# A change to a kernel

A Trainium2 kernel in Tile. Each change is traced through the code before it is run; then its result is given, and at the end why.

## The inputs

From the reference program:

~~~python
D_MODEL = 1024
BATCH = 1
SEQ = 512
DEPTH = 1
GRID_W = 64
CTX_LEN = 256
EPS = 1e-6
RET_HEADS = 4
RET_QK_DIM = 128
RET_V_DIM = 256
RET_QK_WIDTH = RET_HEADS * RET_QK_DIM
RET_V_WIDTH = RET_HEADS * RET_V_DIM
RET_CHUNK = 128
ROPE_BASE = 10000.0
HY_WIDTH = 512
HY_SHORT = 3
HY_POS_DIM = 33
HY_BANDS = (HY_POS_DIM - 1) // 2
HY_FFN = 64
HY_DECAY_TARGET = 1e-2
HY_FAST_PCT = 0.3
HY_SLOW_PCT = 1.5
N_GROUPS = 4
EXPERTS_PER_GROUP = 8
N_EXPERTS = N_GROUPS * EXPERTS_PER_GROUP
TOP_K = 2
EXPERT_HIDDEN = 512
MOE_BLOCK = 128
IN_WIDTH = 2 * RET_QK_WIDTH + 2 * RET_V_WIDTH + 3 * HY_WIDTH + 2 * D_MODEL
IN_SPLITS = (RET_QK_WIDTH, 2 * RET_QK_WIDTH, 2 * RET_QK_WIDTH + RET_V_WIDTH, 2 * RET_QK_WIDTH + 2 * RET_V_WIDTH, 2 * RET_QK_WIDTH + 2 * RET_V_WIDTH + 3 * HY_WIDTH, 2 * RET_QK_WIDTH + 2 * RET_V_WIDTH + 3 * HY_WIDTH + D_MODEL)
kernel_name = 'hybrid_retention_hyena_hmoe_dit'
~~~

The reference program's inputs, by name, type and shape:

~~~text
x: float32 [1, 512, 1024]
c: float32 [1, 1024]
ctx: float32 [1, 256, 1024]
c_ctx: float32 [1024]
ada_w: float32 [1, 1024, 6144]
ada_b: float32 [1, 6144]
norm1_g: float32 [1, 1024]
norm2_g: float32 [1, 1024]
w_in: float32 [1, 1024, 6656]
b_in: float32 [1, 6656]
ret_decay_logit: float32 [1, 2, 4]
ret_w_o: float32 [1, 1024, 1024]
hy_conv_w: float32 [1, 3, 1536]
hy_conv_b: float32 [1, 1536]
hy_ffn_w1: float32 [1, 33, 64]
hy_ffn_b1: float32 [1, 64]
hy_ffn_freq: float32 [1, 64]
hy_ffn_w2: float32 [1, 64, 64]
hy_ffn_b2: float32 [1, 64]
hy_ffn_w3: float32 [1, 64, 1024]
hy_skip: float32 [1, 512]
hy_w_o: float32 [1, 512, 1024]
w_out: float32 [1, 1024, 1024]
router_group_w: float32 [1, 1024, 4]
router_group_b: float32 [1, 4]
router_expert_w: float32 [1, 1024, 32]
router_expert_b: float32 [1, 32]
expert_w1: float32 [1, 32, 1024, 512]
expert_w3: float32 [1, 32, 1024, 512]
expert_w2: float32 [1, 32, 512, 1024]
final_norm_g: float32 [1024]
~~~

## The kernel

This version passes the check below. Parts that the changes do not touch are left out, as marked.

~~~python
import math
from contextlib import ExitStack
import numpy as np
import concourse.bass as bass
import concourse.tile as tile
from concourse import mybir
from concourse._compat import with_exitstack
F32 = mybir.dt.float32
F32R = mybir.dt.float32r
I32 = mybir.dt.int32
AF = mybir.ActivationFunctionType
ALU = mybir.AluOpType
AX = mybir.AxisListType
PSUM = bass.MemoryType.PSUM
EPS = 1e-6
TWO_PI = 2.0 * math.pi
MAGIC = float(1.5 * 2 ** 23)
PI_HI = 6.28125
PI_MID = float(np.float32(TWO_PI - PI_HI))
PI_LO = float(np.float32(TWO_PI - PI_HI - float(np.float32(TWO_PI - PI_HI))))
PI_IN = 3.1415925
# ... lines 22 to 29 stand in the diff
    b = a.astype(np.float32).view(np.uint32).astype(np.uint64)
    b = ((b + 0x7FF + ((b >> 12) & 1)) >> 12 << 12).astype(np.uint32)
    h = b.view(np.float32)
    return h, (a - h).astype(np.float32)
def _constants():
    f = np.float32
# ... lines 36 to 56 left out
    S = -np.sin(np.outer(m, th))
# ... lines 58 to 72 left out
def _qk_perm():
    a = np.concatenate([np.arange(32), 64 + np.arange(32)])
    out = []
    for h in range(0, 4, 2):
        for off in (0, 32):
            for hh in (h, h + 1):
                out.append(hh * 128 + a + off)
    return np.concatenate(out)
def prep(inp):
    g = {k: np.asarray(v) for k, v in inp.items()}
    d = dict(_constants())
    pt = lambda a, n: np.ascontiguousarray(a.reshape(n, 128).T)
# ... lines 85 to 95 stand in the diff
    cols[512:1024] = 512 + perm
    qk = np.concatenate([cols[0:256], cols[512:768], cols[256:512], cols[768:1024]])
    cols[:1024] = qk
    w = g["w_in"][0][:, cols]
    d["w_in"] = np.ascontiguousarray(w.reshape(8, 128, 13, 512).transpose(2, 1, 0, 3))
    b = g["b_in"][0]
    kh = np.empty((128, 4), np.float32)
    a = np.concatenate([np.arange(32), 64 + np.arange(32), 32 + np.arange(32), 96 + np.arange(32)])
    for h in range(4):
        kh[:, h] = b[512 + h * 128 + a]
    d["pp"] = np.ascontiguousarray(np.concatenate([
        np.stack([g["c"][0].reshape(8, 128).T, g["c_ctx"].reshape(8, 128).T], 2).reshape(128, 16),
# ... lines 108 to 114 stand in the diff
    d["ret_w_o"] = r8(g["ret_w_o"][0])
    d["hy_w_o"] = r8(g["hy_w_o"][0])
    d["w_out"] = r8(g["w_out"][0])
    fp = np.zeros((64, 1667), np.float32)
    fp[:33, 0:512] = d.pop("feats")
    fp[:33, 512:576] = g["hy_ffn_w1"][0]
    fp[:, 576:640] = g["hy_ffn_w2"][0]
# ... lines 122 to 130 stand in the diff
    d["w2"] = np.ascontiguousarray(g["expert_w2"][0].reshape(32, 4, 128, 1024).transpose(0, 2, 1, 3))
    return d
@with_exitstack
def body(es: ExitStack, tc: tile.TileContext, d, out, dump=None):
    nc = tc.nc
    V, A, T, G, S = nc.vector, nc.scalar, nc.tensor, nc.gpsimd, nc.sync
    if dump is None:
        dump = lambda n, ap: None
    def bc(src, n=128):
        return bass.AP(tensor=src.tensor, offset=src.offset,
                       ap=[[0, n]] + [list(a) for a in src.ap[1:]])
    if ORDER:
        es.enter_context(tc.manual_schedule(engines=set(
            [mybir.EngineType.PE, mybir.EngineType.SP, mybir.EngineType.Pool][:ORDER])))
    cst = es.enter_context(tc.tile_pool(name="cst", bufs=1, side="left"))
    ps = es.enter_context(tc.tile_pool(name="ps", bufs=8, space=PSUM))
    def bank(name, tag="x"):
        return ps.tile([128, 512], F32, name=name, tag=tag, bufs=4)
    def f(t):
        return t.bitcast(F32)
    def split(h, l, src):
        A.copy(h, src)
        V.tensor_tensor(out=l, in0=src, in1=f(h), op=ALU.subtract)
    def mm3(o, w, x, start, stop):
        T.matmul(o, w[0], x[0], start=start, stop=False)
        T.matmul(o, w[0], x[1], start=False, stop=False)
        T.matmul(o, w[1], x[0], start=False, stop=stop)
    ident = cst.tile([128, 128], F32, name="ident")
    G.memset(ident, 0.0)
    G.affine_select(out=ident, in_=ident, compare_op=ALU.not_equal, fill=1.0, base=0,
                    pattern=[[1, 128]], channel_multiplier=-1)
    flip = cst.tile([128, 128], F32, name="flip")
    G.memset(flip, 0.0)
    G.affine_select(out=flip, in_=flip, compare_op=ALU.not_equal, fill=1.0, base=-127,
                    pattern=[[1, 128]], channel_multiplier=1)
    ones = cst.tile([128, 128], F32, name="ones")
    G.memset(ones, 1.0)
# ... lines 168 to 175 stand in the diff
    pw = t1.enter_context(tc.tile_pool(name="pw", bufs=1, side="left"))
    t1b = ExitStack()
    sm = t1b.enter_context(tc.tile_pool(name="sm", bufs=1, side="right"))
    pb = t1b.enter_context(tc.tile_pool(name="pb", bufs=1, side="right"))
    def wide(name, shape=(128, 1024), dt=F32):
        return pa.tile(list(shape), dt, name=name, tag="a", bufs=NA)
    def ring(name, shape=(128, 1024), dt=F32):
        return pb.tile(list(shape), dt, name=name, tag="c", bufs=NC)
    def slot(name, shape=(128, 512), dt=F32):
        return pb.tile(list(shape), dt, name=name, tag="s", bufs=NB)
    def pair(name, shape=(128, 512)):
        return slot(name + "H", shape, F32R), slot(name + "L", shape, F32R)
    def wide_pair(name, alloc=wide):
        t = alloc(name, (128, 2, 512), F32R)
        return t[:, 0, :], t[:, 1, :]
    def run(gen):
        for _ in gen:
            pass
    def weave(bulk, *chains):
        for _ in bulk:
            for c in chains:
                next(c, None)
    def seq(*gens):
        for g in gens:
            yield from g
# ... lines 201 to 212 stand in the diff
    ups = [sm.tile([128, 514], F32, name="up%d" % i) for i in range(2)]
# ... lines 214 to 221 stand in the diff
        V.tensor_tensor(out=tmp, in0=tmp, in1=ss, op=ALU.mult)
        V.tensor_scalar(out=tmp, in0=tmp, scalar1=-0.5, scalar2=1.5, op0=ALU.mult, op1=ALU.add)
        V.tensor_tensor(out=rs, in0=rs, in1=tmp, op=ALU.mult)
# ... lines 225 to 234 stand in the diff
                w = alloc()
                S.dma_start(w, d["ada_w"][r, :, k, 1024 * hf:1024 * hf + 1024])
                for q in range(2):
                    j = 2 * hf + q
                    T.matmul(p[32 * j:32 * j + 32, :], scT[:, k, :], w[:, 512 * q:512 * q + 512],
# ... lines 240 to 254 stand in the diff
        q = slot("snum")[0:n]
        V.tensor_scalar(out=q, in0=a, scalar1=1.0 / TWO_PI, scalar2=MAGIC, op0=ALU.mult, op1=ALU.add)
        V.tensor_scalar(out=q, in0=q, scalar1=-MAGIC, scalar2=None, op0=ALU.add)
        for cpart in (PI_HI, PI_MID, PI_LO):
            V.scalar_tensor_tensor(out=a, in0=q, scalar=-cpart, in1=a, op0=ALU.mult, op1=ALU.add)
        V.tensor_scalar(out=a, in0=a, scalar1=PI_IN, scalar2=-PI_IN, op0=ALU.min, op1=ALU.max)
        A.activation(dst, a, AF.Sin)
    fsd = [[None] * 4, [None] * 4]
    def filter_steps(fw3, tpos):
# ... lines 264 to 272 left out
        for c in range(4):
            half = []
            for s in range(2):
# ... lines 276 to 282 left out
                junk = slot("fjunk")
                A.activation(junk, win, AF.Abs, accum_out=l1)
                rl = sm.tile([128, 1], F32, name="rl", tag="rl", bufs=4)
# ... lines 286 to 299 left out
    def spectrum_steps():
        for s in range(2):
            fT = []
            for blk in range(4):
# ... lines 304 to 306 left out
                hl = wide("fT", (128, 2, 512), F32R)
# ... lines 308 to 375 left out
    z, vv, x0, ab, ys, yT = [], [], [], [[], []], [], [None] * 4
    def hyena_steps():
# ... lines 378 to 387 left out
        for q in range(4):
# ... lines 389 to 391 left out
            hl = pair("ab")
# ... lines 393 to 396 left out
        for kt in range(4):
            cf = ring("cf", (128, 2, 2, 2, 128), F32R)
            G.dma_start(cf.rearrange("p a b c e -> p (a b c e)"), d["dft_f"][kt])
            X = []
# ... lines 401 to 406 left out
            for s in range(2):
# ... lines 408 to 412 left out
                hl = wide_pair("y")
# ... lines 414 to 437 left out
        for c in range(4):
            p = bank("yc")
            for q in range(4):
                T.transpose(p[:, 128 * q:128 * q + 128], yT[q][:, 128 * c:128 * c + 128], ident if q > 1 else flip)
            V.scalar_tensor_tensor(out=z[c], in0=z[c], scalar=skip[:, c:c + 1], in1=p, op0=ALU.mult, op1=ALU.add)
            V.tensor_tensor(out=z[c], in0=z[c], in1=x0[c], op=ALU.mult)
            dump("hy%d" % c, z[c])
            yield
    def modulate(xt, r, n, alloc, dst):
        for k in range(8):
# ... lines 448 to 455 stand in the diff
        la, lb, lc, ld = (sm.tile([128, 8], F32, name="ls%d" % i) for i in range(4))
        A.activation(la, dec, AF.Abs)
        A.activation(la, la, AF.Exp, scale=-1.0)
        V.tensor_scalar(out=lb, in0=la, scalar1=2.0, scalar2=None, op0=ALU.add)
        V.reciprocal(lb, lb)
        V.tensor_tensor(out=la, in0=la, in1=lb, op=ALU.mult)
        V.tensor_tensor(out=lb, in0=la, in1=la, op=ALU.mult)
# ... lines 463 to 466 left out
        V.tensor_tensor(out=lc, in0=lc, in1=la, op=ALU.mult)
        V.tensor_scalar(out=ld, in0=dec, scalar1=0.0, scalar2=None, op0=ALU.min)
        V.scalar_tensor_tensor(out=lg, in0=lc, scalar=-2.0, in1=ld, op0=ALU.mult, op1=ALU.add)
# ... lines 470 to 472 left out
    def decay_tables(h, alloc):
        lf, lbk = lg[:, h:h + 1], lg[:, 4 + h:5 + h]
        a, b, c = wide("dla")[:, 0:896], ring("dlt")[:, 0:896], alloc("dca")[:, 0:896]
        V.tensor_scalar(out=a, in0=tt, scalar1=0.0, scalar2=lf, op0=ALU.max, op1=ALU.mult)
        V.tensor_scalar(out=b, in0=tt, scalar1=0.0, scalar2=lbk, op0=ALU.min, op1=ALU.mult)
        V.tensor_tensor(out=a, in0=a, in1=b, op=ALU.subtract)
        A.activation(a, a, AF.Exp)
        ts = tt[:, 256:896]
        V.tensor_scalar(out=c[:, 0:640], in0=ts, scalar1=256.0, scalar2=lf, op0=ALU.add, op1=ALU.mult)
        V.tensor_scalar(out=b[:, 0:640], in0=ts, scalar1=-512.0, scalar2=lbk, op0=ALU.add, op1=ALU.mult)
        A.activation(c[:, 0:640], c[:, 0:640], AF.Exp)
        A.activation(b[:, 0:640], b[:, 0:640], AF.Exp, scale=-1.0)
        V.tensor_tensor(out=c[:, 0:640], in0=c[:, 0:640], in1=b[:, 0:640], op=ALU.add)
        tables[h] = (a, c)
    hcT, kcT = [], []
    def context_steps():
# ... lines 489 to 493 left out
        for t in range(2):
            xs = tiles[t]
            rs = rms_col(sm, xs, wide("junk"), "cx")
# ... lines 497 to 514 left out
    def context_keys():
        kcp = [bank("kc", "acc") for _ in range(2)]
        def use(k, h, l):
            for t in range(2):
                ts = slice(128 * t, 128 * t + 128)
# ... lines 520 to 551 left out
        A.activation(a, oA, AF.Identity, bias=b_pt[:, i:i + 1])
        A.activation(b, oB, AF.Identity, bias=b_pt[:, i + 1:i + 2])
        t = [slot("rt") for n in range(2)]
        u = [slot("ru") for n in range(2)]
        V.tensor_tensor(out=t[0], in0=a, in1=cos, op=ALU.mult)
        V.tensor_tensor(out=t[1], in0=b, in1=sin, op=ALU.mult)
        V.tensor_tensor(out=u[0], in0=a, in1=sin, op=ALU.mult)
        V.tensor_tensor(out=u[1], in0=b, in1=cos, op=ALU.mult)
        heads = []
        for s, full in ((0, a), (1, b)):
# ... lines 562 to 568 left out
    scale = 128.0 ** -0.5
# ... lines 570 to 606 left out
    def retention_steps(pr, dca):
        (qh, kh), vs = qks[pr], vss[pr]
        fin = []
        for s in range(2):
# ... lines 611 to 613 left out
            def scores(j):
# ... lines 615 to 623 left out
                tmp = slot("pt")
# ... lines 625 to 641 left out
            osb, sq = [], []
# ... lines 643 to 671 left out
    def gate_ret(gi):
        for i in range(4 * gi, 4 * gi + 4):
            V.tensor_tensor(out=on[i], in0=on[i], in1=sgs[i], op=ALU.mult)
            dump("ret%d" % i, on[i])
            sgs[i] = None
    xnT = [wide("xnT", (128, 2, 512)) for _ in range(4)]
    fpk = wide("fpk")[0:64, 0:643]
    fw3 = wide("fw3")[0:64]
# ... lines 680 to 686 stand in the diff
    for i in range(4):
        S.dma_start(xnT[i], d["xT"][i])
# ... lines 689 to 726 stand in the diff
    weave(conv_group(1, z), spec)
    weave(conv_group(2, vv), spec, context_steps_ := context_steps())
    run(spec)
    run(context_steps_)
    log_decay()
    hyst = hyena_steps()
    weave(conv_group(0, x0), hyst)
# ... lines 734 to 744 left out
    decay_tables(0, wide)
    r0 = retention_steps(0, wide)
    weave(g_group(0), r0)
    weave(g_group(1), r0)
    run(r0)
    gate_ret(0)
    run(qk_group(1))
# ... lines 752 to 788 stand in the diff
        mr, mh = [], []
        def sig(dst, col):
            def evac(o):
                for m in range(4):
                    t = slot("sig")
                    A.activation(t, o[m], AF.Sigmoid, bias=b_pt[:, col + m:col + m + 1])
                    dst.append(t)
# ... lines 796 to 799 left out
        def ev_r(o):
            for m in range(4):
# ... lines 802 to 804 left out
                hl = wide_pair("mixed")
# ... lines 806 to 825 left out
    weave(ro, rest)
    gr, gh, ho, ro = merge_group(1)
    weave(gr, rest)
    weave(gh, rest)
    run(rest)
    run(ho)
# ... lines 832 to 841 stand in the diff
    plan = []
    for p_ in range(16):
        for kc in range(2):
            for wt in ("w1", "w3"):
                for e in range(2):
                    plan.append(d[wt][2 * p_ + e, :, 4 * kc:4 * kc + 4, :].rearrange("p a b -> p (a b)"))
        for kc in range(2):
            for e in range(2):
                plan.append(d["w2"][2 * p_ + e, :, 2 * kc:2 * kc + 2, :].rearrange("p a b -> p (a b)"))
    ready = []
    issued = [0]
    def ahead(n):
        while issued[0] < min(n, len(plan)):
            i = issued[0] % (NR + NR2)
            w = rings[i >= NR].tile([128, 2048], F32, name="ew", tag="ew")
# ... lines 857 to 1014 stand in the diff
        res.extend((gt, xg))
        for t in range(4):
# ... lines 1017 to 1022 stand in the diff
            for t in range(4):
# ... lines 1024 to 1030 stand in the diff
        cs = slice(c0, c0 + 128)
# ... lines 1032 to 1038 stand in the diff
            T.matmul(p[:, 0:4], gt[:, t, cs], whl[:, t], start=(t == 0), stop=(t == 3))
        wsl = wk.tile([128, 1], F32, name="wsl", tag="wsl", bufs=3)
        for e in range(2):
            es_ = slice(64 * e, 64 * e + 64)
            V.tensor_reduce(out=wsl[es_], in_=p[es_, 0:4].rearrange("p (h e) -> p e h", e=2)[:, e, :],
                            axis=AX.X, op=ALU.add)
        return cmb, wsl
# ... lines 1046 to 1056 left out
        V.tensor_tensor(out=hh, in0=hh, in1=ab_[1], op=ALU.mult)
# ... lines 1058 to 1062 left out
        hT_ = wk.tile([128, 512], F32, name="hT", tag="hT", bufs=2)
        V.tensor_copy(hT_, p)
        return hT_
    def down(hT_, wsl, wtile):
        y_ = [bank("y", "acc"), bank("y", "acc")]
        for kc in range(2):
            ws = [wtile(1, kc, 0, e) for e in range(2)]
            for q in range(2):
                k = 2 * kc + q
                for n in range(2):
                    for e in range(2):
# ... lines 1074 to 1081 stand in the diff
            V.scalar_tensor_tensor(out=yv, in0=y_[n], scalar=wsl, in1=gt2[:, ns], op0=ALU.mult, op1=ALU.mult)
            split(yh[:, ns], yl[:, ns], yv)
        return yh, yl
    def combine(part, tiles):
        cmb, (yh, yl) = part
        for t in tiles:
            for n in range(2):
                ns = slice(512 * n, 512 * n + 512)
                p = bank("co")
                c = cmb[:, 128 * t:128 * t + 128]
                T.matmul(p, c, yh[:, ns], start=True, stop=False)
                T.matmul(p, c, yl[:, ns], start=False, stop=True)
                V.tensor_tensor(out=xmid[:, t, ns], in0=xmid[:, t, ns], in1=p, op=ALU.add)
    def main_tile(*_):
        if not ready:
# ... lines 1097 to 1108 stand in the diff
        if c0 == 0:
            nxt = []
            more = chosen(g + 1, nxt) if g < 7 else iter(())
        ahead(issued[0] + 12)
        ab_ = [bank("ga", "acc"), bank("up", "acc")]
# ... lines 1114 to 1119 stand in the diff
            combine(part, (2, 3))
        for _ in range(2):
            next(more, None)
        hT_ = turned(hh)
        for _ in range(2):
            next(more, None)
        cmb, wsl = spr
        if p_ % 2:
            run(more)
            sel = nxt
        if p_ < 15:
            spr = spread(sel[0], 128 * ((p_ + 1) % 2), weights_of(p_ + 1))
        part = (cmb, down(hT_, wsl, main_tile))
    combine(part, range(4))
# ... lines 1134 to 1143 stand in the diff
                for _ in select_steps(pos2, 2, "x", sel):
                    pass
                gt, xg = sel
                def ring_tile(stage, kc, i, e):
# ... lines 1148 to 1150 left out
                    S.dma_start(w, t_[bass.ds(pi * 2 + e, 1), :, n_ * kc:n_ * kc + n_, :].rearrange("o p a b -> p (o a b)"))
                    return w
                cmb, wsl = spread(gt, 0, whl2)
                ab_ = [bank("ga", "acc"), bank("up", "acc")]
                for kc in range(2):
                    up_half(ab_, kc, xg, 0, ring_tile)
                combine((cmb, down(turned(hidden(ab_)), wsl, ring_tile)), range(4))
# ... lines 1158 to 1166 stand in the diff
    import concourse.bacc as _bacc
    import concourse.tile as _tile
    from concourse.bass_utils import run_bass_kernel_spmd as _run
    arrays = prep(inputs)
    nc = _bacc.Bacc("TRN2", target_bir_lowering=False, num_devices=1)
    d = {n: nc.dram_tensor(n, a.shape, mybir.dt.from_np(a.dtype), kind="ExternalInput").ap()
# ... lines 1173 to 1177 left out
~~~

## The check

Each version is built for the chip and then run in the instruction-level simulator with its race detector on. The run must end, and the outputs must be finite and agree with the reference within bounds. A version can fail by a data race, a semaphore race, a deadlock, NaN or inf, wrong values, a read of memory that it has not written, or a refusal by the build. The simulator fills memory that was never written with NaN and refuses most reads of bytes that still belong to an earlier tile. Tile gives a tile its slot at its first write; tiles of one tag take their slots in the order in which the code first writes them, while other ready work may be reordered; a deadlock over slots is found when the kernel is built.

## Change 1, to the kernel above

~~~diff
--- before.py
+++ after.py
@@ -22,8 +22,9 @@
 LN_TERMS = 10
 CAP = 64
 GENERAL = True
-NA, NB, NC, NR, NR2, NW, NH = 13, 33, 4, 7, 2, 3, 3
+NA, NB, NC, NR, NR2, NW, NH = 13, 33, 4, 8, 1, 3, 3
 HP = 100
+HP0 = 1000
 ORDER = 0
 def _hl(a):
     a = np.asarray(a, np.float64)
@@ -85,11 +86,7 @@
     d["xT"] = np.ascontiguousarray(g["x"][0].T.reshape(4, 2, 128, 512).transpose(0, 2, 1, 3))
     d["ctx"] = g["ctx"][0]
     d["ada_w"] = np.ascontiguousarray(g["ada_w"][0].reshape(8, 128, 3, 2048).transpose(2, 1, 0, 3))
-    ab = np.zeros((3, 128, 512), np.float32)
-    for j in range(4):
-        for q in range(2):
-            ab[:, 32 * j + q] = g["ada_b"][0].reshape(3, 4, 512)[:, j]
-    d["ada_b"] = ab
+    d["gt2_b"] = np.ascontiguousarray(g["ada_b"][:, 5120:])
     perm = _qk_perm()
     cols = np.arange(6656)
     cols[:512] = perm
@@ -108,7 +105,8 @@
         pt(g["norm1_g"][0], 8), d.pop("small"), pt(b[cols], 52), kh,
         g["hy_conv_w"][0].reshape(3, 12, 128).transpose(2, 1, 0).reshape(128, 36),
         pt(g["hy_conv_b"][0], 12), pt(g["hy_skip"][0], 4),
-        np.broadcast_to(g["ret_decay_logit"][0].reshape(1, 8), (128, 8)), pt(g["norm2_g"][0], 8)], 1))
+        np.broadcast_to(g["ret_decay_logit"][0].reshape(1, 8), (128, 8)), pt(g["norm2_g"][0], 8),
+        pt(g["ada_b"][0], 48)], 1))
     d["b_v"] = np.ascontiguousarray(b[1024:2048][None])
     d["fnorm"] = g["final_norm_g"][None]
     r8 = lambda a: np.ascontiguousarray(a.reshape(-1, 128, 2, 512).transpose(2, 1, 0, 3))
@@ -122,9 +120,12 @@
     fp[:, 640:643] = np.stack([g["hy_ffn_b1"][0], g["hy_ffn_b2"][0], g["hy_ffn_freq"][0]], 1)
     fp[:, 643:1667] = g["hy_ffn_w3"][0]
     d["fp"] = fp
-    rw = np.concatenate([g["router_group_w"][0], g["router_expert_w"][0]], 1)
-    d["r_w"] = np.ascontiguousarray(rw.reshape(8, 128, 36).transpose(1, 0, 2))
-    d["r_b"] = np.ascontiguousarray(np.concatenate([g["router_group_b"][0], g["router_expert_b"][0]])[:, None])
+    rw = np.zeros((1024, 64), np.float32)
+    rw[:, 0:4], rw[:, 8:40] = g["router_group_w"][0], g["router_expert_w"][0]
+    d["r_w"] = np.ascontiguousarray(rw.reshape(8, 128, 64).transpose(1, 0, 2))
+    rb = np.full((40, 1), -1e30, np.float32)
+    rb[0:4, 0], rb[8:40, 0] = g["router_group_b"][0], g["router_expert_b"][0]
+    d["r_b"] = rb
     ex = lambda a: a[0].reshape(32, 8, 128, 512).transpose(0, 2, 1, 3)
     d["w1"] = np.ascontiguousarray(ex(g["expert_w1"]))
     d["w3"] = np.ascontiguousarray(ex(g["expert_w3"]))
@@ -168,8 +169,8 @@
     epsc = cst.tile([128, 1], F32, name="epsc")
     G.memset(epsc, EPS)
     gt2 = cst.tile([128, 1024], F32, name="gt2")
-    rw = cst.tile([128, 8, 36], F32, name="rw")
-    lconst = cst.tile([128, 36], F32, name="lconst")
+    rw = cst.tile([128, 8, 64], F32, name="rw")
+    lconst = cst.tile([128, 40], F32, name="lconst")
     gt1c, am2c, sh2c = (cst.tile([128, 8], F32, name=n) for n in ("gt1c", "am2c", "sh2c"))
     t1 = ExitStack()
     pa = t1.enter_context(tc.tile_pool(name="pa", bufs=1, side="left"))
@@ -201,12 +202,13 @@
     def pause(n):
         for _ in range(n):
             yield
-    pp = sm.tile([128, 156], F32, name="pp")
+    pp = sm.tile([128, 204], F32, name="pp")
     S.dma_start(pp, d["pp"])
     cc = pp[:, 0:16].rearrange("p (k q) -> p k q", q=2)
     n1, small, b_pt, b_k = pp[:, 16:24], pp[:, 24:32], pp[:, 32:84], pp[:, 84:88]
     cw = pp[:, 88:124].rearrange("p (i j) -> p i j", j=3)
     cb, skip, dec, n2 = pp[:, 124:136], pp[:, 136:140], pp[:, 140:148], pp[:, 148:156]
+    ada_b = pp[:, 156:204].rearrange("p (s k) -> p s k", k=8)
     scT = sm.tile([128, 8, 32], F32, name="scT")
     G.memset(scT, 0.0)
     A.activation(scT[:, :, 0:2], cc, AF.Silu)
@@ -214,8 +216,8 @@
     for up in ups:
         G.memset(up[:, 0:1], 0.0)
         G.memset(up[:, 513:514], 0.0)
-    def rsqrt_mean(rs, ss, width, tmp):
-        V.tensor_scalar(out=ss, in0=ss, scalar1=1.0 / width, scalar2=EPS, op0=ALU.mult, op1=ALU.add)
+    def rsqrt_mean(rs, total, width, tmp, ss):
+        V.tensor_scalar(out=ss, in0=total, scalar1=1.0 / width, scalar2=EPS, op0=ALU.mult, op1=ALU.add)
         A.activation(tmp, ss, AF.Sqrt)
         V.reciprocal(rs, tmp)
         V.tensor_tensor(out=tmp, in0=rs, in1=rs, op=ALU.mult)
@@ -225,10 +227,9 @@
     def rms_col(pool, src, junk, name):
         ss, tmp, rs = (pool.tile([128, 1], F32, name=name + n, tag="rc" + n, bufs=2) for n in ("s", "t", "r"))
         A.activation(junk, src, AF.Square, accum_out=ss)
-        rsqrt_mean(rs, ss, 1024, tmp)
+        rsqrt_mean(rs, ss, 1024, tmp, ss)
         return rs
-    def ada_round(r, rows, alloc, adb):
-        S.dma_start(adb, d["ada_b"][r])
+    def ada_round(r, rows, alloc):
         p = bank("ada")
         for k in range(8):
             for hf in range(2):
@@ -240,15 +241,17 @@
                              start=(k == 0), stop=(k == 7))
             if k < 7:
                 yield
-        V.tensor_tensor(out=rows, in0=p, in1=adb, op=ALU.add)
+        with tc.high_priority(offset=HP0):
+            A.copy(rows, p)
         yield
     def to_columns(rows):
         p = bank("modT")
         for b in range(4):
             T.transpose(p[:, 128 * b:128 * b + 128], rows[:, 128 * b:128 * b + 128], ident)
         return p.rearrange("p (b j z) -> p b j z", b=4, j=4)
-    def columns(dst, pv, j0, r):
-        V.tensor_copy(dst.rearrange("p (j b) -> p b j", j=2), pv[:, :, j0:j0 + 2, r])
+    def columns(dst, pv, j0, r, part):
+        V.tensor_tensor(out=dst.rearrange("p (j b) -> p b j", j=2), in0=pv[:, :, j0:j0 + 2, r],
+                        in1=ada_b[:, part].rearrange("p (j b) -> p b j", j=2), op=ALU.add)
     def sin_of(dst, src, n, fq, b):
         a = slot("sarg")[0:n]
         V.tensor_scalar(out=a, in0=src, scalar1=b, scalar2=fq, op0=ALU.add, op1=ALU.mult)
@@ -448,8 +451,11 @@
             hl = alloc()
             h, l = hl[:, 0, :], hl[:, 1, :]
             xk = xt[k // 2][:, k % 2, :n]
-            V.tensor_scalar(out=xk, in0=xk, scalar1=am1[:, r, k:k + 1], scalar2=sh1[:, r, k:k + 1],
-                            op0=ALU.mult, op1=ALU.add)
+            if k % 2:
+                A.activation(xk, xk, AF.Identity, bias=sh1[:, r, k:k + 1], scale=am1[:, r, k:k + 1])
+            else:
+                V.tensor_scalar(out=xk, in0=xk, scalar1=am1[:, r, k:k + 1], scalar2=sh1[:, r, k:k + 1],
+                                op0=ALU.mult, op1=ALU.add)
             split(h, l, xk)
             dst.append((h, l))
     def log_decay():
@@ -680,7 +686,7 @@
     tpos = slot("tpos")
     feats, fw1, fw2, fb = fpk[0:33, 0:512], fpk[0:33, 512:576], fpk[:, 576:640], fpk[:, 640:643]
     mrow = slot("mrow")
-    ada0 = ada_round(0, mrow, lambda: ring("adaw"), slot("adb"))
+    ada0 = ada_round(0, mrow, lambda: ring("adaw"))
     fst = filter_steps(fw3, tpos)
     S.dma_start(fpk, d["fp"][:, 0:643])
     next(fst)
@@ -689,38 +695,33 @@
         next(ada0)
         if i == 0:
             next(fst)
+        if i == 1:
             S.dma_start(tpos, d["tpos"])
             S.dma_start(fw3, d["fp"][:, 643:1667])
-    pss = bank("ss")
-    sqs = []
+    next(ada0)
+    p = bank("ss")
     for k in range(8):
-        sqs.append(slot("sq"))
-        A.activation(sqs[k], xnT[k // 2][:, k % 2, :], AF.Square)
-    for t in range(4):
-        for k in range(8):
-            T.matmul(pss[:, t:t + 1], sqs[k][:, 128 * t:128 * t + 128], ones[:, 0:1], start=(k == 0), stop=(k == 7))
-    next(ada0)
-    xss, xtmp, xrs = (sm.tile([128, 4], F32, name="xr%d" % i) for i in range(3))
-    V.tensor_copy(xss, pss[:, 0:4])
-    rsqrt_mean(xrs, xss, 1024, xtmp)
-    p = bank("rsb")
-    for t in range(4):
-        dg = slot("dg")[:, 0:128]
-        V.tensor_scalar(out=dg, in0=ident, scalar1=xrs[:, t:t + 1], scalar2=None, op0=ALU.mult)
-        T.matmul(p[:, 128 * t:128 * t + 128], ones, dg, start=True, stop=True)
+        sq = slot("sq")
+        A.activation(sq, xnT[k // 2][:, k % 2, :], AF.Square)
+        T.matmul(p, ones, sq, start=(k == 0), stop=(k == 7))
+        if k % 3 == 2:
+            next(ada0)
+    xss, xtmp, xrs = (slot("xr") for i in range(3))
+    rsqrt_mean(xrs, p, 1024, xtmp, xss)
     for k in range(8):
-        V.tensor_tensor(out=xnT[k // 2][:, k % 2, :], in0=xnT[k // 2][:, k % 2, :], in1=p, op=ALU.mult)
+        V.tensor_tensor(out=xnT[k // 2][:, k % 2, :], in0=xnT[k // 2][:, k % 2, :], in1=xrs, op=ALU.mult)
     for _ in ada0:
         next(fst, None)
     dump("mrow", mrow)
-    pv = to_columns(mrow)
     sh1, am1 = (sm.tile([128, 2, 8], F32, name=n) for n in ("sh1", "am1"))
-    for r in range(2):
-        columns(sh1[:, r], pv, 0, r)
-        columns(am1[:, r], pv, 2, r)
-        V.scalar_tensor_tensor(out=am1[:, r], in0=am1[:, r], scalar=1.0, in1=n1, op0=ALU.add, op1=ALU.mult)
     hT = []
-    modulate(xnT, 0, 512, lambda: pb.tile([128, 2, 512], F32R, name="hT", tag="hT", bufs=8), hT)
+    with tc.high_priority(offset=HP0):
+        pv = to_columns(mrow)
+        for r in range(2):
+            columns(am1[:, r], pv, 2, r, 1)
+            V.scalar_tensor_tensor(out=am1[:, r], in0=am1[:, r], scalar=1.0, in1=n1, op0=ALU.add, op1=ALU.mult)
+            columns(sh1[:, r], pv, 0, r, 0)
+        modulate(xnT, 0, 512, lambda: pb.tile([128, 2, 512], F32R, name="hT", tag="hT", bufs=8), hT)
     for k in range(8):
         dump("hT%d" % k, hT[k])
     spec = seq(fst, spectrum_steps())
@@ -752,37 +753,38 @@
     run(v_group(1))
     decay_tables(2, ring)
     r1 = retention_steps(1, ring)
-    sh2 = wide("sh2")
     def rest_of_modulation():
+        S.dma_start(gt2, bc(d["gt2_b"]))
         for r in (1, 2):
             mrow = wide("mrow")[:, 0:512]
-            yield from ada_round(r, mrow, lambda: ring("adaw"), wide("adb")[:, 0:512])
+            yield from ada_round(r, mrow, lambda: ring("adaw"))
             yield
             pv = to_columns(mrow)
-            columns(gt1c if r == 1 else am2c, pv, 0, 0)
             if r == 1:
-                columns(sh2c, pv, 2, 0)
-            else:
-                V.scalar_tensor_tensor(out=am2c, in0=am2c, scalar=1.0, in1=n2, op0=ALU.add, op1=ALU.mult)
-            for j in range(2):
-                G.partition_broadcast((sh2, gt2)[r - 1][:, 512 * j:512 * j + 512],
-                                      mrow[64 + 32 * j:65 + 32 * j, :])
-            yield
-            if r == 1:
+                columns(gt1c, pv, 0, 0, 2)
+                columns(sh2c, pv, 2, 0, 3)
                 S.dma_start(rw, d["r_w"])
-                rb = sm.tile([36, 1], F32, name="rb")
+                rb = sm.tile([40, 1], F32, name="rb")
                 S.dma_start(rb, d["r_b"])
                 p = bank("lc")
                 for k in range(8):
-                    T.matmul(p[0:36, 0:1], rw[:, k, :], sh2c[:, k:k + 1], start=(k == 0), stop=(k == 7))
-                V.tensor_tensor(out=rb, in0=rb, in1=p[0:36, 0:1], op=ALU.add)
-                rbb = sm.tile([36, 128], F32, name="rbb")
-                V.tensor_copy(rbb, rb.to_broadcast([36, 128]))
+                    T.matmul(p[0:40, 0:1], rw[:, k, 0:40], sh2c[:, k:k + 1], start=(k == 0), stop=(k == 7))
+                V.tensor_tensor(out=rb, in0=rb, in1=p[0:40, 0:1], op=ALU.add)
+                rbb = sm.tile([40, 128], F32, name="rbb")
+                V.tensor_copy(rbb, rb.to_broadcast([40, 128]))
                 yield
                 p = bank("lc")
-                T.matmul(p[:, 0:36], rbb, ident[0:36, 0:36], start=True, stop=True)
-                V.tensor_copy(lconst, p[:, 0:36])
-                yield
+                T.matmul(p[:, 0:40], rbb, ident[0:40, 0:40], start=True, stop=True)
+                V.tensor_copy(lconst, p[:, 0:40])
+            else:
+                columns(am2c, pv, 0, 0, 4)
+                V.scalar_tensor_tensor(out=am2c, in0=am2c, scalar=1.0, in1=n2, op0=ALU.add, op1=ALU.mult)
+                for j in range(2):
+                    t = wide("g2")[:, 0:512]
+                    js = slice(512 * j, 512 * j + 512)
+                    G.partition_broadcast(t, mrow[64 + 32 * j:65 + 32 * j, :])
+                    V.tensor_tensor(out=gt2[:, js], in0=gt2[:, js], in1=t, op=ALU.add)
+            yield
     hyp, mixed = [], []
     rest = rest_of_modulation()
     def merge_group(ch):
@@ -832,10 +834,9 @@
     run(ro)
     t1b.close()
     r2 = es.enter_context(tc.tile_pool(name="r2", bufs=1, side="right", reuse_waits="tile"))
-    xm = [r2.tile([128, 2, 512], F32, name="xm%d" % i) for i in range(4)]
+    xm = [r2.tile([128, 2, 512], F32, name="xm%d" % i, tag="xm", bufs=4) for i in range(4)]
     h2 = [r2.tile([128, 4, 1024], F32R, name="h2%s" % n) for n in "HL"]
-    lgt = r2.tile([128, 4, 36], F32, name="lgt")
-    mtmp, mrs = (r2.tile([128, 4], F32, name="mr%d" % i) for i in range(2))
+    rsb = r2.tile([128, 2, 4, 128], F32R, name="rsb")
     rings = [es.enter_context(tc.tile_pool(name="ring", bufs=NR, side="right", reuse_waits="tile"))]
     for i in range(4):
         S.dma_start(xm[i], d["xT"][i])
@@ -857,158 +858,144 @@
             S.dma_start(w, plan[issued[0]])
             ready.append(w)
             issued[0] += 1
-    xa, rl = [None] * 8, []
+    xa, sq2, rl = [None] * 8, [None] * 8, []
     def out_group(ch):
         def evac(o):
+            if not rl:
+                rl.append(bank("rl"))
             for m in range(4):
                 k = 4 * ch + m
                 xk = xm[k // 2][:, k % 2, :]
                 V.scalar_tensor_tensor(out=xk, in0=o[m], scalar=gt1c[:, k:k + 1], in1=xk, op0=ALU.mult, op1=ALU.add)
+                if m % 2 == 0:
+                    xw = wide("xa", (128, 2, 512))
+                    sw = wide("sq2", (128, 2, 512))
+                xa[k], sq2[k] = xw[:, m % 2, :], sw[:, m % 2, :]
+                if ch and m % 2:
+                    V.tensor_scalar(out=xa[k], in0=xk, scalar1=am2c[:, k:k + 1], scalar2=None, op0=ALU.mult)
+                else:
+                    A.activation(xa[k], xk, AF.Copy, scale=am2c[:, k:k + 1])
+                A.activation(sq2[k], xk, AF.Square)
         return fm_group(src_of(d["w_out"][ch]), 8, mixed, "wo", evac)
     def router_steps(ch):
-        p = bank("rl")
-        rl.append(p)
-        half = []
-        for m in range(4):
-            k = 4 * ch + m
-            xk = xm[k // 2][:, k % 2, :]
-            if m % 2 == 0:
-                xw = wide("xa", (128, 2, 512))
-                sw = wide("sq2", (128, 2, 512))
-            xa[k], sq = xw[:, m % 2, :], sw[:, m % 2, :]
-            A.activation(sq, xk, AF.Square)
-            A.activation(xa[k], xk, AF.Copy, scale=am2c[:, k:k + 1])
-            half.append(sq)
-        yield
+        for k in range(4 * ch, 4 * ch + 4):
+            T.matmul(rl[0][0:64], rw[:, k, :], xa[k], start=(k == 0), stop=(k == 7))
+            T.matmul(rl[0][64:96], ones[:, 0:32], sq2[k], start=(k == 0), stop=(k == 7))
+            yield
+    def turn_steps(n, tag):
         for t in range(4):
-            ts = slice(128 * t, 128 * t + 128)
-            for m in range(4):
-                T.matmul(p[:, t:t + 1], half[m][:, ts], ones[:, 0:1], start=(m == 0), stop=(m == 3))
-            for m in range(4):
-                k = 4 * ch + m
-                T.matmul(p[:, 4 + 36 * t:40 + 36 * t], xa[k][:, ts], rw[:, k, :], start=(m == 0), stop=(m == 3))
+            ns = slice(512 * n, 512 * n + 512)
+            p = bank("h2t", tag)
+            for q in range(4):
+                T.transpose(p[:, 128 * q:128 * q + 128], xa[4 * n + q][:, 128 * t:128 * t + 128], ident)
+            split(h2[0][:, t, ns], h2[1][:, t, ns], p)
             yield
     run(out_group(0))
     ahead(NR)
-    weave(out_group(1), seq(pause(1), router_steps(0)))
+    early = seq(pause(1), router_steps(0), turn_steps(0, "x"))
+    weave(out_group(1), early)
+    run(early)
     run(router_steps(1))
-    rsum = r2.tile([128, 148], F32, name="rsum")
-    V.tensor_copy(rsum, rl[0][:, 0:148])
-    V.tensor_tensor(out=rsum, in0=rsum, in1=rl[1][:, 0:148], op=ALU.add)
-    rsqrt_mean(mrs, rsum[:, 0:4], 1024, mtmp)
-    V.tensor_tensor(out=lgt, in0=rsum[:, 4:148].rearrange("p (t e) -> p t e", t=4),
-                    in1=mrs[:, :, None].to_broadcast([128, 4, 36]), op=ALU.mult)
-    V.tensor_tensor(out=lgt, in0=lgt, in1=lconst[:, None, :].to_broadcast([128, 4, 36]), op=ALU.add)
+    t1e = es.enter_context(ExitStack())
+    rt = t1e.enter_context(tc.tile_pool(name="rt", bufs=1, side="right"))
+    rk = lambda name, shape: rt.tile(shape, F32, name=name)
+    rsum = rk("rsum", [96, 512])
+    V.tensor_copy(rsum, rl[0][0:96])
+    p = bank("lt")
+    for t in range(4):
+        T.transpose(p[:, 96 * t:96 * t + 96], rsum[:, 128 * t:128 * t + 128], ident[0:96, 0:96])
+    run(turn_steps(1, "acc"))
+    pv = p[:, 0:384].rearrange("p (t e) -> p t e", t=4)
+    mss, mtmp, mrs = (rk("mr%d" % i, [128, 4]) for i in range(3))
+    rsqrt_mean(mrs, pv[:, :, 64], 1024, mtmp, mss)
+    lgt = rk("lgt", [128, 4, 40])
+    V.tensor_tensor(out=lgt, in0=pv[:, :, 0:40], in1=mrs[:, :, None].to_broadcast([128, 4, 40]), op=ALU.mult)
+    V.tensor_tensor(out=lgt, in0=lgt, in1=lconst[:, None, :].to_broadcast([128, 4, 40]), op=ALU.add)
     dump("lgt", lgt)
-    for t in range(4):
-        for n in range(2):
-            ns = slice(512 * n, 512 * n + 512)
-            p = bank("h2t", "acc")
-            for q in range(4):
-                T.transpose(p[:, 128 * q:128 * q + 128], xa[4 * n + q][:, 128 * t:128 * t + 128], ident)
-            hl = [h[:, t, ns] for h in h2]
-            hf = wide("hf")[:, 0:512]
-            V.scalar_tensor_tensor(out=hf, in0=p, scalar=mrs[:, t:t + 1], in1=sh2[:, ns],
-                                   op0=ALU.mult, op1=ALU.add)
-            split(hl[0], hl[1], hf)
-        dump("h2_%d" % t, (h2[0][:, t, :], h2[1][:, t, :]))
     t1.close()
     wk = es.enter_context(tc.tile_pool(name="wk", bufs=1, side="left"))
-    rk = lambda name, shape: wk.tile(shape, F32, name=name)
-    def b3(t, n):
-        return t[:, :, None].to_broadcast([128, 4, n])
+    def b8(t):
+        return t[:, :, :, None].to_broadcast([128, 4, 5, 8])
     rank = rk("rank", [128, 8])
     G.iota(rank, pattern=[[-1, 8]], base=8, channel_multiplier=0, allow_small_or_imprecise_dtypes=True)
-    def softmax(src, n, name):
-        m = rk(name + "m", [128, 4])
-        V.tensor_reduce(out=m, in_=src, axis=AX.X, op=ALU.max)
-        e = rk(name + "e", [128, 4, n])
-        V.tensor_tensor(out=e, in0=src, in1=b3(m, n), op=ALU.subtract)
-        A.activation(e, e, AF.Exp)
-        V.tensor_reduce(out=m, in_=e, axis=AX.X, op=ALU.add)
-        V.reciprocal(m, m)
-        V.tensor_tensor(out=e, in0=e, in1=b3(m, n), op=ALU.mult)
-        return e
-    def top(src, n, name):
-        m = rk(name + "v", [128, 4])
-        V.tensor_reduce(out=m, in_=src, axis=AX.X, op=ALU.max)
-        t = rk(name + "t", [128, 4, n])
-        V.tensor_tensor(out=t, in0=src, in1=b3(m, n), op=ALU.is_equal)
-        V.tensor_tensor(out=t, in0=t, in1=rank[:, None, 0:n].to_broadcast([128, 4, n]), op=ALU.mult)
-        q = rk(name + "q", [128, 4])
-        V.tensor_reduce(out=q, in_=t, axis=AX.X, op=ALU.max)
-        V.tensor_tensor(out=t, in0=t, in1=b3(q, n), op=ALU.is_equal)
-        return m, t
-    gp = softmax(lgt[:, :, 0:4], 4, "gp")
-    pst, ohg = top(gp, 4, "tg")
-    el = rk("el", [128, 4, 4, 8])
-    ing = rk("ing", [128, 4, 8])
-    for t in range(4):
-        V.tensor_tensor(out=el[:, t], in0=lgt[:, t, 4:36].rearrange("p (g e) -> p g e", g=4),
-                        in1=ohg[:, t, :, None].to_broadcast([128, 4, 8]), op=ALU.mult)
-    V.tensor_reduce(out=ing, in_=el.rearrange("p t g e -> p t e g"), axis=AX.X, op=ALU.add)
-    ep = softmax(ing, 8, "ep")
-    w1_, oh1 = top(ep, 8, "t1")
-    V.scalar_tensor_tensor(out=ep, in0=oh1, scalar=-2.0, in1=ep, op0=ALU.mult, op1=ALU.add)
-    w2_, oh2 = top(ep, 8, "t2")
-    wsum = rk("wsum", [128, 4])
-    V.tensor_tensor(out=wsum, in0=w1_, in1=w2_, op=ALU.add)
-    V.reciprocal(wsum, wsum)
-    V.tensor_tensor(out=pst, in0=pst, in1=wsum, op=ALU.mult)
-    V.tensor_tensor(out=w1_, in0=w1_, in1=pst, op=ALU.mult)
-    V.tensor_tensor(out=w2_, in0=w2_, in1=pst, op=ALU.mult)
-    a8, wt8 = rk("a8", [128, 4, 8]), rk("wt8", [128, 4, 8])
-    V.tensor_tensor(out=a8, in0=oh1, in1=oh2, op=ALU.add)
-    V.tensor_tensor(out=oh1, in0=oh1, in1=b3(w1_, 8), op=ALU.mult)
-    V.tensor_tensor(out=oh2, in0=oh2, in1=b3(w2_, 8), op=ALU.mult)
-    V.tensor_tensor(out=wt8, in0=oh1, in1=oh2, op=ALU.add)
-    asg, wt = rk("asg", [128, 4, 32]), rk("wt", [128, 4, 32])
-    for t in range(4):
-        og = ohg[:, t, :, None].to_broadcast([128, 4, 8])
-        for dst, src in ((asg, a8), (wt, wt8)):
-            V.tensor_tensor(out=dst[:, t].rearrange("p (g e) -> p g e", g=4),
-                            in0=src[:, t, None, :].to_broadcast([128, 4, 8]), in1=og, op=ALU.mult)
-    dump("wt", wt)
     tri = rk("tri", [128, 128])
     G.memset(tri, 1.0)
     G.affine_select(out=tri, in_=tri, compare_op=ALU.is_gt, fill=0.0, base=0, pattern=[[1, 128]],
                     channel_multiplier=-1)
-    pc = bank("cum")
-    T.matmul(pc[:, 0:128], tri, asg.rearrange("p t e -> p (t e)"), start=True, stop=True)
-    pt_ = bank("tot")
-    T.matmul(pt_[:, 0:128], ones, asg.rearrange("p t e -> p (t e)"), start=True, stop=True)
-    off = rk("off", [128, 5, 32])
-    V.memset(off[:, 0], 0.0)
+    slots = wk.tile([128, CAP], F32, name="slots")
+    G.iota(slots, pattern=[[1, CAP]], base=1, channel_multiplier=0, allow_small_or_imprecise_dtypes=True)
+    e = rk("e", [128, 4, 5, 8])
+    m = rk("m", [128, 4, 5])
+    lv = lgt.rearrange("p t (s e) -> p t s e", e=8)
+    V.tensor_reduce(out=m, in_=lv, axis=AX.X, op=ALU.max)
+    V.tensor_tensor(out=e, in0=lv, in1=b8(m), op=ALU.subtract)
+    A.activation(e, e, AF.Exp)
+    V.tensor_reduce(out=m, in_=e, axis=AX.X, op=ALU.add)
+    V.reciprocal(m, m)
+    V.tensor_tensor(out=e, in0=e, in1=b8(m), op=ALU.mult)
+    def top(name):
+        v, t, q = rk(name + "v", [128, 4, 5]), rk(name + "t", [128, 4, 5, 8]), rk(name + "q", [128, 4, 5])
+        V.tensor_reduce(out=v, in_=e, axis=AX.X, op=ALU.max)
+        V.tensor_tensor(out=t, in0=e, in1=b8(v), op=ALU.is_equal)
+        V.tensor_tensor(out=t, in0=t, in1=rank[:, None, None, :].to_broadcast([128, 4, 5, 8]), op=ALU.mult)
+        V.tensor_reduce(out=q, in_=t, axis=AX.X, op=ALU.max)
+        V.tensor_tensor(out=t, in0=t, in1=b8(q), op=ALU.is_equal)
+        return v, t
+    v1, oh1 = top("t1")
+    V.scalar_tensor_tensor(out=e, in0=oh1, scalar=-2.0, in1=e, op0=ALU.mult, op1=ALU.add)
+    v2, oh2 = top("t2")
+    ohg = oh1[:, :, 0, 0:4]
+    oh1e, oh2e = oh1[:, :, 1:5], oh2[:, :, 1:5]
+    asg, wt, wv = (rk(n, [128, 4, 4, 8]) for n in ("asg", "wt", "wv"))
+    V.tensor_tensor(out=asg, in0=oh1e, in1=oh2e, op=ALU.add)
+    V.tensor_tensor(out=asg, in0=asg, in1=ohg[:, :, :, None].to_broadcast([128, 4, 4, 8]), op=ALU.mult)
+    asgf = asg.rearrange("p t g e -> p (t g e)")
+    pc = bank("cum")[:, 0:128]
+    T.matmul(pc, tri, asgf, start=True, stop=False)
+    for t in range(1, 4):
+        T.matmul(pc[:, 32 * t:128], ones, asgf[:, 0:128 - 32 * t], start=False, stop=(t == 3))
+    pos = wk.tile([128, 4, 32], F32, name="pos")
+    V.scalar_tensor_tensor(out=pos.rearrange("p t e -> p (t e)"), in0=pc, scalar=1.0, in1=asgf,
+                           op0=ALU.add, op1=ALU.mult)
+    def shares():
+        gw = rk("gw", [128, 4, 4])
+        V.tensor_tensor(out=gw, in0=v1[:, :, 1:5], in1=v2[:, :, 1:5], op=ALU.add)
+        V.reciprocal(gw, gw)
+        V.tensor_tensor(out=gw, in0=gw, in1=v1[:, :, 0:1].to_broadcast([128, 4, 4]), op=ALU.mult)
+        V.tensor_tensor(out=gw, in0=gw, in1=ohg, op=ALU.mult)
+        for v, oh, o_ in ((v1, oh1e, wt), (v2, oh2e, wv)):
+            V.tensor_tensor(out=v[:, :, 1:5], in0=v[:, :, 1:5], in1=gw, op=ALU.mult)
+            V.tensor_tensor(out=o_, in0=oh, in1=v[:, :, 1:5, None].to_broadcast([128, 4, 4, 8]), op=ALU.mult)
+        V.tensor_tensor(out=wt, in0=wt, in1=wv, op=ALU.add)
+        dump("wt", wt)
+        wtv = wt.rearrange("p t g (a e) -> p t (g a) e", e=2)
+        A.copy(wHL[:, :, :, 0, :], wtv)
+        V.tensor_tensor(out=wHL[:, :, :, 1, :], in0=wtv, in1=f(wHL[:, :, :, 0, :]), op=ALU.subtract)
+        pt_ = bank("tot")[:, 0:32]
+        for t in range(4):
+            T.matmul(pt_, ones, asgf[:, 32 * t:32 * t + 32], start=(t == 0), stop=(t == 3))
+        mx, steps = rk("mx", [128, 1]), rk("steps", [128, 8])
+        V.tensor_reduce(out=mx, in_=pt_, axis=AX.X, op=ALU.max)
+        G.iota(steps, pattern=[[CAP, 8]], base=0, channel_multiplier=0, allow_small_or_imprecise_dtypes=True)
+        V.tensor_scalar(out=steps, in0=steps, scalar1=mx, scalar2=None, op0=ALU.is_lt)
+        V.tensor_reduce(out=mx, in_=steps, axis=AX.X, op=ALU.add)
+        V.tensor_copy(nrounds, mx)
+    wHL = wk.tile([128, 4, 16, 2, 2], F32R, name="wHL")
+    nrounds = wk.tile([128, 1], I32, name="nrounds")
     for t in range(4):
-        V.tensor_tensor(out=off[:, t + 1], in0=off[:, t], in1=pt_[:, 32 * t:32 * t + 32], op=ALU.add)
-    posm = rk("posm", [128, 4, 32])
-    V.tensor_tensor(out=posm.rearrange("p t e -> p (t e)"), in0=off[:, 0:4].rearrange("p t e -> p (t e)"),
-                    in1=pc[:, 0:128], op=ALU.add)
-    V.scalar_tensor_tensor(out=posm, in0=posm, scalar=1.0, in1=asg, op0=ALU.add, op1=ALU.mult)
-    V.tensor_scalar(out=posm, in0=posm, scalar1=-1.0, scalar2=None, op0=ALU.add)
-    dump("posm", posm)
-    wHL = wk.tile([128, 4, 16, 2, 2], F32R, name="wHL")
-    wtv = wt.rearrange("p t (a e) -> p t a e", e=2)
-    A.copy(wHL[:, :, :, 0, :], wtv)
-    V.tensor_tensor(out=wHL[:, :, :, 1, :], in0=wtv, in1=f(wHL[:, :, :, 0, :]), op=ALU.subtract)
-    slots = rk("slots", [128, CAP])
-    G.iota(slots, pattern=[[1, CAP]], base=0, channel_multiplier=0, allow_small_or_imprecise_dtypes=True)
-    mx, steps = rk("mx", [128, 1]), rk("steps", [128, 8])
-    V.tensor_reduce(out=mx, in_=off[:, 4], axis=AX.X, op=ALU.max)
-    G.iota(steps, pattern=[[CAP, 8]], base=0, channel_multiplier=0, allow_small_or_imprecise_dtypes=True)
-    V.tensor_scalar(out=steps, in0=steps, scalar1=mx, scalar2=None, op0=ALU.is_lt)
-    V.tensor_reduce(out=mx, in_=steps, axis=AX.X, op=ALU.add)
-    nrounds = wk.tile([128, 1], I32, name="nrounds")
-    V.tensor_copy(nrounds, mx)
+        rb_ = mrs[:, t:t + 1].to_broadcast([128, 128])
+        A.copy(rsb[:, 0, t], rb_)
+        V.tensor_tensor(out=rsb[:, 1, t], in0=rb_, in1=f(rsb[:, 0, t]), op=ALU.subtract)
     xmid = wk.tile([128, 4, 1024], F32, name="xmid")
-    for t in range(4):
-        for n in range(2):
-            p = bank("xmt", "acc")
-            for q in range(4):
-                k = 4 * n + q
-                T.transpose(p[:, 128 * q:128 * q + 128], xm[k // 2][:, k % 2, 128 * t:128 * t + 128], ident)
-            A.copy(xmid[:, t, 512 * n:512 * n + 512], p)
-        dump("xm_%d" % t, xmid[:, t, :])
+    def residual():
+        for t in range(4):
+            for n in range(2):
+                p = bank("xmt")
+                for q in range(4):
+                    k = 4 * n + q
+                    T.transpose(p[:, 128 * q:128 * q + 128], xm[k // 2][:, k % 2, 128 * t:128 * t + 128], ident)
+                A.copy(xmid[:, t, 512 * n:512 * n + 512], p)
+            dump("xm_%d" % t, xmid[:, t, :])
     def select_steps(pos, n, name, res):
         gt = wk.tile([128, 4, n * CAP], F32R, name="gt" + name, tag="gt", bufs=2)
         xg = []
@@ -1017,6 +1004,11 @@
             V.tensor_tensor(out=gt[:, t].rearrange("p (e s) -> p e s", s=CAP),
                             in0=slots[:, None, :].to_broadcast([128, n, CAP]),
                             in1=pos[:, t, :, None].to_broadcast([128, n, CAP]), op=ALU.is_equal)
+        p = bank("rss")[:, 0:n * CAP]
+        for i in range(8):
+            T.matmul(p, rsb[:, i % 2, i // 2], gt[:, i // 2], start=(i == 0), stop=(i == 7))
+        rss = wk.tile([128, n * CAP], F32, name="rss", tag="rss", bufs=2)
+        A.copy(rss, p)
         for k in range(8):
             ks = slice(128 * k, 128 * k + 128)
             p = bank("xg")[:, 0:n * CAP]
@@ -1024,7 +1016,8 @@
                 T.matmul(p, h2[0][:, t, ks], gt[:, t], start=(t == 0), stop=False)
                 T.matmul(p, h2[1][:, t, ks], gt[:, t], start=False, stop=(t == 3))
             x_ = wk.tile([128, n * CAP], F32, name="xg" + name, tag="xg", bufs=16)
-            A.copy(x_, p)
+            V.tensor_tensor(out=x_, in0=p, in1=rss, op=ALU.mult)
+            A.activation(x_, x_, AF.Identity, bias=sh2c[:, k:k + 1])
             xg.append(x_)
             yield
     def spread(gt, c0, whl):
@@ -1032,7 +1025,7 @@
         p = bank("cmb")
         for t in range(4):
             T.transpose(p[:, 128 * t:128 * t + 128], f(gt[:, t, cs]), ident)
-        cmb = wk.tile([128, 512], F32R, name="cmb", tag="cmb", bufs=3)
+        cmb = wk.tile([128, 512], F32R, name="cmb", tag="cmb", bufs=2)
         V.tensor_copy(cmb, p)
         p = bank("wsl")
         for t in range(4):
@@ -1074,8 +1067,8 @@
                         T.matmul(y_[n][64 * e:64 * e + 64], hT_[:, 128 * k + 64 * e:128 * k + 64 * e + 64],
                                  ws[e][:, 1024 * q + 512 * n:1024 * q + 512 * n + 512],
                                  start=(k == 0), stop=(k == 3))
-        yh = wk.tile([128, 1024], F32R, name="yh", tag="yh", bufs=2)
-        yl = wk.tile([128, 1024], F32R, name="yl", tag="yl", bufs=2)
+        yh = wk.tile([128, 1024], F32R, name="yh", tag="yh", bufs=1)
+        yl = wk.tile([128, 1024], F32R, name="yl", tag="yl", bufs=1)
         for n in range(2):
             ns = slice(512 * n, 512 * n + 512)
             yv = wk.tile([128, 512], F32, name="yv", tag="hh", bufs=3)
@@ -1097,12 +1090,14 @@
             ahead(issued[0] + 1)
         return ready.pop(0)
     def chosen(g, res):
-        return select_steps(posm[:, :, 4 * g:4 * g + 4], 4, "m", res)
+        return select_steps(pos[:, :, 4 * g:4 * g + 4], 4, "m", res)
     def weights_of(p):
         return wHL[:, :, p].rearrange("p t h e -> p t (h e)")
     rings.append(es.enter_context(tc.tile_pool(name="ring2", bufs=max(NR2, 1), side="left", reuse_waits="tile")))
     sel, nxt, part = [], [], None
     run(chosen(0, sel))
+    shares()
+    t1e.close()
     spr = spread(sel[0], 0, weights_of(0))
     for p_ in range(16):
         g, c0 = p_ // 2, 128 * (p_ % 2)
@@ -1114,6 +1109,8 @@
         up_half(ab_, 0, sel[1], c0, main_tile)
         if part:
             combine(part, (0, 1))
+        else:
+            residual()
         up_half(ab_, 1, sel[1], c0, main_tile)
         hh = hidden(ab_)
         if part:
@@ -1134,10 +1131,10 @@
     if GENERAL:
         rounds = nc.values_load(nrounds[0:1, 0:1], min_val=0, max_val=8)
         with tc.For_i(1, rounds, 1):
-            V.tensor_scalar(out=posm, in0=posm, scalar1=-float(CAP), scalar2=None, op0=ALU.add)
+            V.tensor_scalar(out=pos, in0=pos, scalar1=-float(CAP), scalar2=None, op0=ALU.add)
             with tc.For_i(0, 16, 1) as pi:
                 pos2 = wk.tile([128, 4, 2], F32, name="pos2", tag="pos2")
-                V.tensor_copy(pos2, posm[:, :, bass.ds(pi * 2, 2)])
+                V.tensor_copy(pos2, pos[:, :, bass.ds(pi * 2, 2)])
                 whl2 = wk.tile([128, 4, 4], F32R, name="whl2", tag="whl2")
                 V.tensor_copy(whl2, f(wHL[:, :, bass.ds(pi, 1)].rearrange("p t a h e -> p t (a h e)")))
                 sel = []
@@ -1158,9 +1155,9 @@
     fn = wk.tile([128, 1024], F32, name="fn", tag="gt", bufs=2)
     S.dma_start(fn, bc(d["fnorm"]))
     for t in range(4):
-        junk = wk.tile([128, 1024], F32, name="junk3", tag="yl", bufs=2)
+        junk = wk.tile([128, 1024], F32, name="junk3", tag="yl", bufs=1)
         ss = rms_col(wk, xmid[:, t, :], junk, "f")
-        o = wk.tile([128, 1024], F32, name="fo", tag="yh", bufs=2)
+        o = wk.tile([128, 1024], F32, name="fo", tag="yh", bufs=1)
         V.scalar_tensor_tensor(out=o, in0=xmid[:, t, :], scalar=ss, in1=fn, op0=ALU.mult, op1=ALU.mult)
         S.dma_start(out[0, 128 * t:128 * t + 128, :], o)
 def kernel(**inputs):
~~~

### Trace

1. Hunks in order.
 - Constants: NR 7→8, NR2 2→1, HP0 added.
 - prep: `ada_b` becomes 48 columns of `pp` plus `gt2_b`; the router is padded to 64 columns and a 40-row bias.
 - cst: `rw` [128,8,64], `lconst` 40 wide.
 - `pp` 204 wide; `rsqrt_mean` gains `ss`; `ada_round` copies without bias; `columns` adds it.
 - modulate: odd k on ScalarE.
 - Start: sum of squares through a ones matmul, `xr` slots, priorities.
 - `rest_of_modulation`: no `sh2`; `gt2` by DMA plus add.
 - r2: `rsb` added; `xa`/`sq2` written in evac; one `rl` bank; `turn_steps`.
 - Routing in pool `rt`, with 1-based positions; `shares`; `residual`.
 - `select_steps`: `rss` scaling and shift.
 - bufs of cmb, yh, yl cut; the tail follows.

2. Packed columns: 16+8+8+52+4+36+12+4+8+8 = 156, plus 48 = 204, the slice `pp[:, 156:204]`. `pt(...,48)` puts element 128(8s+k)+p at (p, s, k). Round 1 covers 2048..4095, so j 0,1 is part 2 and j 2,3 part 3; the calls use `0, 0, 2` and `2, 0, 3`. Round 2 uses part 4. `gt2_b` starts at 5120, part 5. All match.

3. Start. `ada_round` yields 7+1 times. The loop takes four, the bare `next(ada0)` a fifth, k=2 and k=5 make seven, and `for _ in ada0` runs k=7 and the copy. So `mrow` is written before `to_columns(mrow)`. The four groups `p[32 * j:32 * j + 32, :]` fill all 128 partitions, so the full `A.copy(rows, p)` reads no unwritten row. The `tpos` and `fw3` loads move to i==1, but `fst` is not advanced between i==0 and that point.

4. `T.matmul(p, ones, sq...)` gives each partition the per-token sum, so `xrs` [128,512] multiplies `xnT` directly. `V.tensor_scalar(out=ss, in0=total...)` has one PSUM input; later steps use SBUF. The ScalarE branch of modulate computes scale*in+bias with [128,1] operands, the same affine.

5. `rl` bank: the router writes rows 0..63, quadrants 0 and 1; the squares write 64..95, quadrant 2. Does the second `start=(k == 0)` erase the first group's bits? The Trainium skill's PSUM page limits the clear to the bank times the quadrants written, so these are independent. Rows 40..63 come from zero columns. `rsum` [96,512] reads rows 0..95, all written. Transposes take K=96 and `ident[0:96, 0:96]`, landing 96t..96t+95, 384 columns; `pv[:, :, 64]` is the sum of squares.

6. Tag "a", 13 slots. At evac of group 0: eight `mixed` pairs plus two xa and two sq2 = 12. For group 1, `mixed` is read last by that group's matmuls; if evac follows them, as its list `o` of four outputs implies, its four tiles find freed slots. `sh2` and `adb` no longer occupy any, while two `g2` are short-lived. `fm_group` itself is left out. No slot cycle appears.

7. PSUM tags: `rl` keeps one of four "x" banks from the first router matmul to `V.tensor_copy(rsum, rl[0][0:96])`; before, two were kept. `turn_steps(0, "x")` needs others one at a time. `lt` is held while `turn_steps(1, "acc")` uses the other tag. `split` has ScalarE and VectorE read one bank, but the subtract also reads h, hence is ordered.

8. Routing. Padding -1e30 passes the identity matmul as finite values; `-1e30 * 0` is zero. Exp of about -1e30 gives 0. Set 0 then holds the group softmax, sets 1..4 per-group expert softmaxes. `top` compares with the maximum and uses ranks 8..1, so the lowest index wins. After `-2.0` on the winner, the second top is found. `ohg` masks all but the chosen group. `gw` is p_group/(v1+v2) times the mask, equal to the old `pst` formula.

9. Positions: `tri` gives the count inside a tile. t=1 adds asg tile T-1 to tile T, t=2 adds T-2, t=3 adds T-3: tile 3 receives 2, 1, 0. Columns after the start carry set bits, so they add. `(pc+1)*asg` is 1..; unassigned is 0, and `slots` begins at base 1, so 0 never matches. Subtracting CAP in the rounds loop keeps that. Only columns 96..127 are addressed with `stop=True`; the skill says last_mm has no observable effect on hardware.

10. Late normalisation: `h2` now holds x*am2 split. `rss`: out[m,s] = sum over tokens of rs*gt, the chosen token's rs on every partition, hi and lo over eight matmuls. Then `x_ = p*rss` and bias `sh2c`, giving the former normalised input. Do empty slots, which now carry sh2, leak? Their `wsl` sums zero and their `cmb` rows are zero. Writers: `rsb` is filled by the `rb_` loop before `run(chosen(0, sel))`; `sh2c` in round r=1.

11. `shares` uses `wHL` and `nrounds`, assigned before the call; its tiles come from `rt`, closed just after. On the right the stack is r2, ring, rt, so rt is on top when closed. `wHL` is complete before `weights_of(0)` is read.

12. Buffers. cmb with 2: iteration p holds p-1 and p; `combine(part, (2, 3))` precedes the spread of p+1, leaving p and p+1. yh/yl with 1: both combines come before the next `down`. Rings: i%9, `ahead(NR)` issues 0..7 into ring 0, and index 8 first comes after `ring2` exists. `residual` fills all of `xmid` in iteration 0, before the combine of iteration 1.

13. Space, bytes. r2: 16384+32768+4096 = 53248; ring 65536; rt about 7400; right about 126200. Left later: cst 7970, wk about 67750 (xmid 16384, gt 8192, xg 16384, rss 2048, cmb 4096, yh+yl 8192, hh 6144, hT 4096, small ones), ring2 8192: about 83900. Total about 210100 against about 208 KiB, if `hidden` uses only the printed tags. While t1 is alive: 7970 + pa 53248 + 126200 = 187400, leaving about 25500 for `pw`, whose tiles are left out. That total cannot be formed; the earlier phase with pb 116736 and sm about 7000 is a similar size, within about 3 KB.

14. Operands: GpSimd touches SBUF only (`partition_broadcast` to `g2`, iotas); the f32r matmuls pair `rsb` with `gt`, both F32R. VectorE reads one PSUM tensor each time.

15. Weighing. No certain fault appears. The tightest unknown is the space beside `pw`. The riskiest new access is the rss gather and shift, closed by zero weights in empty slots and by the `rb_` loop writing `rsb` first. The forecast is a pass, with a refusal for space the main alternative.

Verdict before the run: it passes the check (chance of passing: 79 in 100).

### Result

The version passed the check.

## Why change 1 passed

A near version read memory that it had not written, or went out of bounds:

~~~text
RuntimeError: Attempt to read data for sbuf tensor h2H_4472 (id: 811) accessed memory that's potentially conflicting with
  - hT_321 (line 724, id: 87)
~~~

From that version to this one:

~~~diff
--- before.py
+++ after.py
@@ -893,5 +893,7 @@
     run(out_group(0))
     ahead(NR)
-    weave(out_group(1), seq(pause(1), router_steps(0), turn_steps(0, "x")))
+    early = seq(pause(1), router_steps(0), turn_steps(0, "x"))
+    weave(out_group(1), early)
+    run(early)
     run(router_steps(1))
     t1e = es.enter_context(ExitStack())
~~~

The riskiest point is whether every block of `h2` is written before `select_steps` reads it. `h2` is now filled only by `turn_steps`: call 0 writes columns 0..511, call 1 columns 512..1023, for four t each.

Call 0 sits in a chain that `weave` advances once per yield of `out_group(1)`. Its work takes nine advances: one for `pause(1)`, four for `router_steps(0)`, four for `turn_steps(0, "x")`. `weave` stops when the bulk generator ends, and any steps left over are not emitted unless the chain is advanced again later. How often `fm_group` yields is not printed.

The line that closes this is `run(early)`, which drains the chain for any count. `run(turn_steps(1, "acc"))` does the same for the other half.

The near version lacks `run(early)` and keeps no name for the chain. Its message has a read of `h2H_4472` meeting bytes of `hT_321`. `hT` lived in `pb`, on the right side and closed with `t1b`; `r2` then reused that side. So at least one `h2` block was never written; which t is not named, likely t=3.

The deciding rules are the code's `weave` and the stated check that a read of an earlier tile's bytes is refused. In the kernel before change 1, plain loops over t and n wrote all of `h2`.

The trace in hindsight. The forecast was right. 

The deciding risk was not closed, though. Step 10 takes it that `h2` "now holds x*am2 split" without listing its writers, and step 7 treats `turn_steps(0, "x")` only as a user of banks. The nine advances against the yields of `out_group(1)` were never counted, and `run(early)` is not mentioned. Step 15 names the rss gather as the riskiest access instead.

Step 6 rested on the left-out `fm_group`, and step 13 could not form the total with `pw`; the pass settles both for the build. Nothing about a chip was run.

To carry over. When a change moves a buffer's writes into a generator woven with another loop, count the advances they need against those the loop gives, and look for the line that drains the rest before the first read.
